# A change to a kernel

A Trainium2 kernel in Tile. Each change is traced through the code before it is run; then its result is given, and at the end why.

## The inputs

From the reference program:

~~~python
D_MODEL = 1024
BATCH = 1
SEQ = 2048
DEPTH = 1
D_MIX = D_MODEL
N_GROUPS = 4
GROUP = D_MIX // N_GROUPS
HEAD_DIM = 64
LRU_BLOCKS = GROUP // HEAD_DIM
LRU_BLOCK_DIM = GROUP // LRU_BLOCKS
LRU_CONV = 4
LRU_C = 8.0
SC_CONV = 3
FOX_HEADS = GROUP // HEAD_DIM
NSA_HEADS = GROUP // HEAD_DIM
CMP_LEN = 32
CMP_STRIDE = 16
CMP_HIDDEN = 128
SLC_BLOCK = 64
SLC_TOPK = 16
WINDOW = 512
Q_BLOCK = 128
REL_BUCKETS = 32
REL_MAX_DIST = 128
D_FF = ((8 * D_MODEL // 3 + 255) // 256) * 256
NEG_INF = -1e30
BIG = 1e30
RMS_EPS = 1e-6
C_LRU_X = 0
C_LRU_G = C_LRU_X + GROUP
C_SC_B = C_LRU_G + GROUP
C_SC_C = C_SC_B + GROUP
C_SC_X = C_SC_C + GROUP
C_FOX_Q = C_SC_X + GROUP
C_FOX_K = C_FOX_Q + GROUP
C_FOX_V = C_FOX_K + GROUP
C_FOX_F = C_FOX_V + GROUP
C_NSA_Q = C_FOX_F + FOX_HEADS
C_NSA_KV = C_NSA_Q + GROUP
C_NSA_G = C_NSA_KV + 6 * HEAD_DIM
N_IN = C_NSA_G + 3 * NSA_HEADS
kernel_name = "hymba_style_hybrid_lru_conv_fox_nsa"
_drawn_inputs = setup_inputs
def setup_inputs(seed: int = 0) -> dict:
    key = jax.random.key(seed)
    ks = jax.random.split(key, 24)
    f32 = jnp.float32
    nl = DEPTH
    def nrm(k, shape, scale):
        return jax.random.normal(k, shape, f32) * scale
    u = jax.random.uniform(ks[7], (nl, GROUP), f32, 0.9, 0.999)
    return {
        'x': jax.random.normal(ks[0], (BATCH, SEQ, D_MODEL), f32),
        'norm_mix': 1.0 + nrm(ks[1], (nl, D_MODEL), 0.02),
        'w_in': nrm(ks[2], (nl, D_MODEL, N_IN), D_MODEL ** -0.5),
        'lru_conv_w': nrm(ks[3], (nl, LRU_CONV, GROUP), LRU_CONV ** -0.5),
        'lru_conv_b': nrm(ks[4], (nl, GROUP), 0.02),
        'lru_w_gates': nrm(ks[5], (nl, 2, LRU_BLOCKS, LRU_BLOCK_DIM, LRU_BLOCK_DIM), LRU_BLOCK_DIM ** -0.5),
        'lru_b_gates': nrm(ks[6], (nl, 2, GROUP), 0.02),
        'lru_lambda': jnp.log(u) - jnp.log1p(-u),
        'sc_conv_w': nrm(ks[8], (nl, SC_CONV, GROUP), SC_CONV ** -0.5),
        'fox_f_bias': 3.0 + nrm(ks[9], (nl, FOX_HEADS), 0.1),
        'fox_qk_norm': 1.0 + nrm(ks[10], (nl, 2, HEAD_DIM), 0.02),
        'nsa_qk_norm': 1.0 + nrm(ks[11], (nl, 4, HEAD_DIM), 0.02),
        'nsa_cmp_pos': nrm(ks[12], (nl, 2, CMP_LEN, HEAD_DIM), 0.1),
        'nsa_cmp_w1': nrm(ks[13], (nl, 2, CMP_LEN, HEAD_DIM, CMP_HIDDEN), (CMP_LEN * HEAD_DIM) ** -0.5),
        'nsa_cmp_w2': nrm(ks[14], (nl, 2, CMP_HIDDEN, HEAD_DIM), CMP_HIDDEN ** -0.5),
        'nsa_gate_bias': nrm(ks[15], (nl, 3 * NSA_HEADS), 0.02),
        'rel_bias': nrm(ks[16], (REL_BUCKETS, NSA_HEADS), 0.2),
        'out_norm': 1.0 + nrm(ks[17], (nl, N_GROUPS, GROUP), 0.02),
        'w_out': nrm(ks[18], (nl, D_MIX, D_MODEL), D_MIX ** -0.5),
        'norm_ffn': 1.0 + nrm(ks[19], (nl, D_MODEL), 0.02),
        'w_gate_up': nrm(ks[20], (nl, D_MODEL, 2 * D_FF), D_MODEL ** -0.5),
        'w_down': nrm(ks[21], (nl, D_FF, D_MODEL), D_FF ** -0.5),
    }
def setup_inputs(seed=0):
    import zlib
    import numpy as np
    out = dict(_drawn_inputs(seed))
    spreads = {}
    factors = {'lru_b_gates': 8.0,
     'fox_f_bias': 39.216,
     'fox_qk_norm': 6.906,
     'nsa_qk_norm': 7.197,
     'nsa_gate_bias': 8.0,
     'out_norm': 3.703,
     'norm_ffn': 5.117,
     'rel_bias': 4.051}
    for name, (base, spread) in spreads.items():
        noise = np.random.default_rng([zlib.crc32(name.encode()), seed]).standard_normal(out[name].shape)
        drawn = base * np.exp(spread * noise) if base else spread * noise
        out[name] = __import__('jax').numpy.asarray(drawn.astype(out[name].dtype))
    for name, factor in factors.items():
        out[name] = (out[name] * factor).astype(out[name].dtype)
    return out
~~~

## The kernel

This version passes the check below. Parts that the changes do not touch are left out, as marked.

~~~python
import itertools
import math
from contextlib import ExitStack
import numpy as np
import concourse.bass as bass
import concourse.tile as tile
from concourse import mybir
from concourse.masks import make_identity
from concourse._compat import with_exitstack
F32 = mybir.dt.float32
F32R = mybir.dt.float32r
AF = mybir.ActivationFunctionType
# ... lines 13 to 15 left out
T = 2048
D = 1024
NT = T // 128
KD = D // 128
G = 256
DFF = 2816
NF = DFF // 128
# ... lines 23 to 31 left out
R_FQ, R_FK, R_NQ, R_KC, R_KSW, R_POS = 46, 47, 48, 49, 50, 51
# ... lines 33 to 58 left out
    def __init__(self, engine, time, key, fn, after=(), take=(), use=(), more=0.0, then=None):
        self.engine, self.time, self.key, self.fn, self.then = engine, time, key, fn, then
# ... lines 61 to 69 left out
class Plan:
# ... lines 71 to 95 left out
    def run(self):
        while True:
            best = None
            for engine, ops in self.cand.items():
                starts = [(t, op) for op in ops for t in (self.start_of(op),) if t is not None]
                if starts:
                    t0 = min(t for t, _ in starts)
                    t, op = min(((t, op) for t, op in starts if t <= t0 + SLACK), key=lambda x: (x[1].key, x[0]))
                    if best is None or t0 < best[0]:
                        best = t0, t, op
            if best is None:
                break
            _, t, op = best
            self.cand[op.engine].remove(op)
            op.start, op.end = t, t + op.time
            self.free[op.engine] = op.end
            self.order.append(op)
            if op.then:
                op.then(op)
            for b in op.take:
                b.ring.taken.append(b)
            for b in op.use:
                b.left -= 1
                b.end = max(b.end, op.end + op.more)
            for n in op.next:
                n.left -= 1
                lag = 0.0 if n.engine == op.engine == "PE" else AFTER.get(op.engine, 0.0) + BEFORE.get(n.engine, 0.0)
                n.ready = max(n.ready, op.end + op.more + lag)
                if n.left == 0:
                    self.cand.setdefault(n.engine, []).append(n)
        assert len(self.order) == self.count, "operations wait for each other"
        for op in sorted(self.order, key=lambda op: op.start):
            op.fn()
# ... lines 129 to 133 left out
def f(ap):
    return ap.bitcast(F32)
@with_exitstack
def kernel_body(ctx, tc, x, norm_mix, w_in, lru_conv_w, lru_conv_b, lru_w_gates, lru_b_gates,
# ... lines 138 to 141 left out
    PE, ACT, DVE, POOL, SP = nc.tensor, nc.scalar, nc.vector, nc.gpsimd, nc.sync
    x2, out2 = x[0], out[0]
    w_in2, w_out2, wgu, wdn = w_in[0], w_out[0], w_gate_up[0], w_down[0]
    const = ctx.enter_context(tc.tile_pool(name="const", bufs=1, reuse_waits="tile"))
    dram = ctx.enter_context(tc.tile_pool(name="dram", bufs=1, space=DRAM))
# ... lines 147 to 151 left out
    xf_d = [dram.tile([7, KD // 2, 128, 512], F32, name=f"xf_d{b}") for b in range(2)]
    hf_d = [[dram.tile([7, 128, 512], F32, name=f"hf_d{b}_{k}") for k in range(NF // 2)] for b in range(2)]
    tw_d = [dram.tile([4, 128, 512], F32, name=f"tw_d{k}") for k in range(NF // 2)]
# ... lines 155 to 162 left out
    held = BC.enter_context(tc.tile_pool(name="held", bufs=1, reuse_waits="tile"))
# ... lines 164 to 173 left out
        PE.matmul(ps, ah, bh, start=start, stop=False)
        PE.matmul(ps, ah, bl, start=False, stop=False)
        PE.matmul(ps, al, bh, start=False, stop=stop)
    def log1p(acc, e, z, s):
        DVE.tensor_scalar(acc, e, 2.0, None, op0=OP.add)
# ... lines 179 to 185 left out
        DVE.scalar_tensor_tensor(acc, acc, 2.0, z, op0=OP.mult, op1=OP.mult)
    def newton(r, ms, tmp):
        DVE.scalar_tensor_tensor(tmp, ms, EPS, r, op0=OP.add, op1=OP.mult)
        DVE.scalar_tensor_tensor(tmp, tmp, -0.5, r, op0=OP.mult, op1=OP.mult)
        DVE.scalar_tensor_tensor(r, tmp, 1.5, r, op0=OP.add, op1=OP.mult)
    def rstd(dst, ssq, tmp, mean):
        DVE.tensor_scalar(ssq, ssq, mean, None, op0=OP.mult)
# ... lines 193 to 195 left out
    with ExitStack() as A:
        xp = A.enter_context(tc.tile_pool(name="xp", bufs=1, reuse_waits="tile"))
        tri = xp.tile([128, 128], F32, name="tri")
        DVE.memset(tri, 1.0)
        POOL.affine_select(tri, tri, pattern=[[1, 128]], compare_op=OP.is_ge, fill=0.0, base=0, channel_multiplier=-1)
        flg = xp.tile([128, NT, 16], F32, name="flg")
        xh, xl = [], []
        for b in range(4):
            xh.append(xp.tile([128, KD, 512], F32R, name=f"xh{b}"))
            xl.append(xp.tile([128, KD, 512], F32R, name=f"xl{b}"))
        wk = A.enter_context(tc.tile_pool(name="wk", bufs=1, reuse_waits="tile"))
        def wload(pool, name, ui):
            raw = pool.tile([128, KD, 128], F32, name="wraw", tag=name, bufs=2)
# ... lines 209 to 223 left out
        with ExitStack() as A1:
            wj = A1.enter_context(tc.tile_pool(name="wj", bufs=1, reuse_waits="tile"))
            s1 = A1.enter_context(tc.tile_pool(name="s1", bufs=1, reuse_waits="tile"))
            xs = A1.enter_context(ExitStack())
            xs_pool = xs.enter_context(tc.tile_pool(name="xs", bufs=4, reuse_waits="tile"))
# ... lines 229 to 231 left out
            xt = {}
            def load_x(i):
                xt[i] = xs_pool.tile([128, D], F32, name="xt")
# ... lines 235 to 242 left out
            def wchunk(g, q):
                raw = s1.tile([128, 2, 512], F32, name="raw", bufs=2)
# ... lines 245 to 296 left out
            def x_block(b):
                step = 1 if b == 0 else 4
# ... lines 299 to 313 left out
            def rows(g, t):
# ... lines 315 to 328 left out
            def qk_done(g, t, z):
# ... lines 330 to 340 left out
                def turn():
# ... lines 342 to 344 left out
                    hl = s1.tile([128, 2, 512], F32R, name="hl", tag="e2", bufs=2)
                    parts = [(0, 256, qgain[:, 0:1]), (256, 512, col(R_FK))] if g == 0 else \
# ... lines 347 to 356 left out
            ws = {}
# ... lines 358 to 387 left out
        wr = A.enter_context(tc.tile_pool(name="wr", bufs=2, reuse_waits="tile"))
        with ExitStack() as A2:
            tm = A2.enter_context(tc.tile_pool(name="tm", bufs=2, reuse_waits="tile"))
# ... lines 391 to 393 left out
            psk = A2.enter_context(tc.tile_pool(name="psk", bufs=1, space=PSUM, reuse_waits="tile"))
# ... lines 395 to 397 left out
            def drain():
                todo = later[:]
                del later[:]
                for fn in todo:
                    fn()
# ... lines 403 to 412 left out
            def y_out(g, c, j, y, sq):
# ... lines 414 to 417 left out
                def sums():
# ... lines 419 to 426 left out
                hl = tm.tile([128, 2, 512], F32R, name="hl")
# ... lines 428 to 457 left out
            def compress():
                for i in range(2):
# ... lines 460 to 464 left out
                    hp = psk.tile([128, 512], F32, name="kps")
# ... lines 466 to 500 left out
            def fox_decay():
# ... lines 502 to 512 left out
                on = t1.tile([128, 128], F32, name="on", tag="hg")
# ... lines 514 to 516 left out
                def sums():
# ... lines 518 to 528 left out
            def lru_setup():
                DVE.memset(wg, 0.0)
                for c in range(2):
                    for g in range(2):
                        for hh in range(2):
                            hs = slice(hh * 64, (hh + 1) * 64)
# ... lines 535 to 563 left out
            def lrux_block(c, zx, j):
# ... lines 565 to 570 left out
                ACT.copy(xr[:, 3:515], zx)
# ... lines 572 to 577 left out
                def fin():
# ... lines 579 to 583 left out
                    it = tm.tile([128, 2, 512], F32, name="it", tag="hl")
# ... lines 585 to 598 left out
                later.append(fin)
            def lrug_block(c, zg, j):
# ... lines 601 to 609 left out
                later.append(fin)
            def scx_block(c, z, j):
                if j == 0:
                    newfull(f"u{c}")
                ACT.copy(full[f"u{c}"][:, j * 512:(j + 1) * 512], z)
            def scc_block(c, z, j):
                tt = tm.tile([128, 516], F32, name="tt", tag="a")
                if j == 0:
                    DVE.memset(tt[:, 0:2], 0.0)
                else:
                    DVE.tensor_copy(tt[:, 0:2], state["tt"][:, 512:514])
                state["tt"] = tt
                js = slice(j * 512, (j + 1) * 512)
                u = full[f"u{c}"][:, js]
                DVE.tensor_mul(tt[:, 2:514], z, u)
                DVE.tensor_scalar(u, tt[:, 2:514], col(R_SCW + 4 + c), None, op0=OP.mult)
                for k in (1, 0):
                    DVE.scalar_tensor_tensor(u, tt[:, k:k + 512], col(R_SCW + 2 * k + c), u, op0=OP.mult,
                                             op1=OP.add)
            def scb_block(c, z, j):
                js = slice(j * 512, (j + 1) * 512)
# ... lines 631 to 635 left out
                later.append(fin)
# ... lines 637 to 647 left out
            wos = [(k, n) for k in range(KD) for n in range(2)]
            raws = {2: wload(wr, "wraw", 2)}
            for ui, j in steps:
                fn, arg = units[ui]
                if fn is scx_block and arg == 0 and j == 0:
                    bias_tables()
                z = proj(ws[ui], j)
# ... lines 655 to 658 left out
                if j == 3:
                    if ui + 2 < len(units):
                        ws[ui + 2] = wsplit(raws.pop(ui + 2), ui + 2)
                    if ui + 3 < len(units):
                        raws[ui + 3] = wload(wr, "wraw", ui + 3)
                if ui > 4 and wos:
                    wo_prep(*wos.pop(0))
                drain()
                fn(arg, z, j)
            drain()
            drain()
# ... lines 670 to 672 left out
    yc = yo.tile([128, NT, 256], F32, name="yc")
    yd = yo.tile([128, NT, 256], F32, name="yd")
    with ExitStack() as B:
# ... lines 676 to 687 left out
        B.enter_context(tc.manual_schedule(engines={mybir.EngineType.PE, mybir.EngineType.Activation,
                                                    mybir.EngineType.DVE, mybir.EngineType.Pool,
                                                    mybir.EngineType.SP}))
# ... lines 691 to 696 left out
        def buf(name):
# ... lines 698 to 719 left out
        POOL.affine_select(cf, cf, pattern=[[-1, 128]], compare_op=OP.is_ge, fill=BIG, base=0, channel_multiplier=1)
        POOL.tensor_copy(cm, cf)
        POOL.tensor_copy(identr, ident)
        def tables():
# ... lines 724 to 744 left out
            for engine, key, time, fn in (("Pool", 0, 2.2, base), ("SP", 1, 2.0, load), ("Pool", 4, 2.2, skewed),
                                          ("Pool", 5, 0.5, blocks)):
                op = add(engine, time, key, fn, after=[op] if op else [], more=3.0 if fn is load else 0.0)
            return op
        tabop = tables()
        class Load:
            def __init__(self, name, key, shape, pool, tag, parts, seconds):
                self.buf = buf(name)
                def fn():
                    self.tile = pool.tile(shape, F32R, name=tag, tag=tag)
                    for dst, src in parts(f(self.tile)):
                        SP.dma_start(dst, src)
                self.op = add("SP", 0.5, key, fn, take=[self.buf], more=seconds)
        def load_k(ft, half, key):
            hs = slice(half * 64, (half + 1) * 64)
            return Load("k", key, [128, T], kk, "k",
                        lambda k: [(k[0:64], qk_d[ft, 0, hs, :]), (k[64:128], qk_d[ft, 1, hs, :])], 4.0)
        def load_v(i, key):
            return Load("v", key, [128, NT, 128], kv, "v",
                        lambda v: [(v, v_d[i].rearrange("(t p) d -> p t d", p=128))], 5.0)
        def load_q(ft, half, b, n, key, name="q", pool=qp, tag="q"):
            hs = slice(half * 64, (half + 1) * 64)
            src = qk_d[ft][:, hs, b * n:(b + 1) * n].rearrange("a p t -> p a t")
            return Load(name, key, [128, 2, n], pool, tag, lambda q: [(q[0:64], src), (q[64:128], src)], 4.0)
        def split(key, tp, turn, tpb, sel):
            phb, plb, pfb = buf("ph"), buf("pl"), buf("pf")
            def new(x, dt=F32R):
                tp[x] = pq.tile([128, 2, 256], dt, name=x, tag=x, bufs=NPF if x == "pf" else NPH)
            def first():
                x = "ph" if tp["way"] == 0 else "pf"
                new(x, F32 if tp["way"] else F32R)
                for ix, _ in sel:
                    ACT.copy(tp[x][ix], tp["tp"][ix])
                if tp["way"] == 2:
                    new("ph")
                    ACT.copy(tp["ph"], tp["tp"])
            def second():
                if tp["way"] == 1:
                    new("ph")
                    DVE.tensor_copy(tp["ph"], tp["pf"])
                elif tp["way"] == 0:
                    new("pl")
                    for ix, _ in sel:
                        DVE.tensor_sub(tp["pl"][ix], tp["tp"][ix], f(tp["ph"][ix]))
            def third():
                if tp["way"]:
                    new("pl")
                    POOL.tensor_sub(tp["pl"], tp["pf"], f(tp["ph"]))
            a = add("Activation", sum(0.05 + 0.00083 * n for _, n in sel), key, first, take=[pfb], use=[tpb], after=[turn])
            d = add("DVE", 0.34, key, second, take=[phb], use=[pfb, tpb], after=[a])
            p = add("Pool", 1.23, key, third, take=[plb], use=[pfb, phb], after=[d])
            def choose(op):
                d.time = sum(0.07 + 0.00104 * n for _, n in sel)
                ways = [dict(Activation=a.time, DVE=d.time)]
                if len(sel) == 1 and sel[0][1] == 512 and plan.pool < POOLED:
                    ways += [dict(Activation=a.time, DVE=0.34), dict(Activation=2 * a.time)]
# ... lines 801 to 817 left out
        def to_rows(key, c, oc, o, ob_in, last, r, y, new, rop, before):
            obb, tpb, tb = buf("ob"), buf("tp"), buf("t")
            def copy():
                c["ob"] = sm.tile([128, 256], F32, name="ob", tag="ob", bufs=4)
                ACT.copy(c["ob"], oc[o])
# ... lines 823 to 833 left out
            def fold():
                t = c["t"]
                if new:
# ... lines 837 to 840 left out
            def choose(op):
                way["act"] = plan.best(op, [dict(DVE=0.34), dict(Activation=0.34)])
                if way["act"]:
                    d.engine = "Activation"
            way = {}
            a = add("Activation", 0.27, key, copy, take=[obb], use=[ob_in], after=[last])
            p = add("PE", 0.22, key, turn, take=[tpb], use=[obb], after=[a], then=choose)
            d = add("DVE", 0.34, key + 1, scale, take=[tb], use=[tpb], after=[p, rop])
            return add("Pool", 0.42 if new else 0.94, key + 1, fold, use=[tb], after=[d] + before)
# ... lines 850 to 852 left out
        def add_unit(u, s0):
# ... lines 854 to 859 left out
            for a in range(2):
# ... lines 861 to 863 left out
                pads.append(pad)
                if u["near"] and w == 5:
                    parts = [(0, 3), (3, 2)]
                else:
                    cuts = sorted({0, w} | set(range(4 - pad, w, 4)))
                    parts = [(p, x - p) for p, x in zip(cuts, cuts[1:])]
                order += [(n, a, p, pw, w) for n, (p, pw) in enumerate(parts)]
                for x in range(0, w + pad, 8):
                    P[a][x // 8] = buf("P")
                if u["sel"] and qt >= 8:
# ... lines 874 to 878 left out
                    bb = buf("bt")
                    prev["bt"] = [add("Pool", 1.23, lead - 1, both, take=[bb],
                                      after=[tabop, selop[qt]] + prev["bt"])]
                    summed.append((bb, prev["bt"][0]))
            lastT = [None, None]
            for n, a, p, pw, w in sorted(order):
# ... lines 885 to 890 left out
                Sb = buf("S")
                def score(a=a, qt=qt, b0=b0, pw=pw, m=m, more=more, n=n):
                    S = c["S", a, n] = pss.tile([128, 512], F32, name="S", tag="S")
                    qs = slice((qt % 4) * 128, (qt % 4) * 128 + 128)
# ... lines 895 to 912 left out
                S = add("PE", 0.107 * (max(m, 2) + len(more)), lead + n * 0.01, score, take=[Sb],
                        use=[u["k"].buf, u["q"].buf],
# ... lines 915 to 923 left out
                if p + pw == w:
                    for x in P[a]:
# ... lines 926 to 932 left out
                        exps[a][x] = add("Activation", exp_time(c1 - c0), s0 - ELEAD + 0.1 * x, expo, use=[P[a][x]],
                                         after=[lastT[a]])
            def recip():
                r = c["r"] = sm.tile([128, 2], F32, name="r", tag="r")
                DVE.reciprocal(r, c["sum"][:, 0])
                if u["gate"] is not None:
                    DVE.tensor_mul(r, r, gates[:, q0:q0 + 2, u["gate"]])
            def sums():
# ... lines 941 to 944 left out
            if len(allx) > 2:
                allx = [add("Pool", 0.15 * (len(allx) - 2), s0, sums, after=allx)]
# ... lines 947 to 949 left out
            rop = add("DVE", 0.1 if u["gate"] is None else 0.35, s0 + len(groups) - 1, recip, after=allx)
            ob = buf("o")
            for gi, g in enumerate(groups):
                s = s0 + gi
                tpb = buf("tp")
                cells = [(si, a, sl[a] - los[a] + pads[a]) for si, sl in enumerate(g) for a in range(2) if sl[a] is not None]
# ... lines 956 to 961 left out
                used = sorted({(a, kt // 8) for _, a, kt in cells})
                runs = []
                for si, sl in enumerate(g):
                    if sl[0] == sl[1]:
                        runs.append((si, sl[0], slice(0, 256)))
                    else:
                        runs += [(si, sl[a], slice(a * 128, (a + 1) * 128)) for a in range(2) if sl[a] is not None]
                A = slice(None)
                if len(g) == 2 and g[1][0] is not None:
                    sel = [((A, A, A), 512)]
                else:
                    sel = [((A, si, A), 256) if sl[0] is not None else ((A, si, slice(128, 256)), 128)
                           for si, sl in enumerate(g)]
                last = gi == len(groups) - 1
                def pv(runs=runs, tp=tp, gi=gi, last=last):
                    if gi == 0:
                        c["o"] = obank[:, next(turns) % 2]
                    todo = [(si, kt, cs, x) for si, kt, cs in runs for x in ("ph", "pl")]
                    for i, (si, kt, cs, x) in enumerate(todo):
                        PE.matmul(c["o"][:, cs], u["v"].tile[:, kt, :], tp[x][:, si, cs], start=gi == 0 and i == 0,
# ... lines 982 to 985 left out
                phb, plb, done = split(s, tp, tr, tpb, sel)
                prev["pv"] = [add("PE", 0.214 * len(runs), s - 0.5, pv,
                                  take=[] if gi else [ob], use=[u["v"].buf, phb, plb] + ([ob] if gi else []),
                                  after=done + [u["v"].op] + prev["pv"])]
            to_rows(s, c, c, "o", ob, prev["pv"][0], lambda: c["r"], u["y"][:, q0:q0 + 2, h * 64:(h + 1) * 64], u["new"],
                    rop, [] if u["new"] else [yops[u["pair"], h]])
# ... lines 992 to 995 left out
        def fox_units(s):
            for h in range(4):
# ... lines 998 to 1002 left out
                for g in range(4):
                    tpb = buf("tp")
                    cb.append(buf(("c", g)))
# ... lines 1006 to 1011 left out
                    def copy(g=g, crow=crow):
                        ACT.copy(crow[g], crow["tp", g])
                    key = s - LEAD - 4 + g
                    p = add("PE", 0.434, key, turn, take=[tpb, cb[-1]])
                    cops.append(add("Activation", 0.48, key, copy, use=[tpb, cb[-1]], after=[p]))
                for p in range(8):
                    if p and p % 2 == 0:
                        q = load_q(h // 2, h % 2, p // 2, 512, s - LEAD - 12)
                    u = dict(pair=p, lo=lambda qt: 0, q=q, k=k, v=v, h=h, y=yc, new=True, gate=None, near=False, sel=False,
# ... lines 1021 to 1032 left out
        def nsa_units(s):
# ... lines 1034 to 1036 left out
            for early in (True, False):
                for h in range(4):
                    for p in range(8) if early else range(4, 8):
                        if p % 2 == 0:
                            q = load_q(4 + h // 2, h % 2, p // 2, 512, s - LEAD - 12)
                        if (p < 4) == early:
                            u = dict(pair=p, lo=lambda qt: 0, q=q, k=ks, v=vs, h=h, y=yd, new=False, gate=4 + h,
# ... lines 1044 to 1048 left out
                        if early:
                            u = dict(pair=p, lo=lambda qt: max(qt - 4, 0), q=q, k=kw, v=vw, h=h, y=yd, new=False,
                                     gate=8 + h, near=True, sel=False,
# ... lines 1052 to 1056 left out
        def add_cmp(p, s):
            q0 = 2 * p
            qs = [load_q(4 + h // 2, h % 2, p, 256, s - 10, ("qc", h), cp, f"qc{h}") for h in range(4)]
            Pb = buf("Pc")
# ... lines 1061 to 1063 left out
            for a in range(2):
                for g in range(2):
                    Sb = buf("S")
                    def score(a=a, g=g):
                        if a == g == 0:
                            for n in ("sums", "rr", "rg", "mn", "th"):
# ... lines 1070 to 1083 left out
                    def expo(a=a, g=g):
                        for h in (2 * g, 2 * g + 1):
                            P = c["P"][:, a, h]
                            ACT.activation(P, P, AF.Exp, bias=c["mn"][:, a, h:h + 1], scale=-1.0,
                                           accum_out=c["sums"][:, a, h:h + 1])
                    key = s + 2 * a + g
                    S = add("PE", 0.43, key, score, take=[Sb], use=[qs[2 * g].buf, qs[2 * g + 1].buf],
# ... lines 1091 to 1095 left out
                    exps.append(add("Activation", 0.77, key, expo, use=[Pb], after=[b]))
            def norm():
                DVE.tensor_scalar(c["rr"], c["sums"], TINY, None, op0=OP.max)
                DVE.reciprocal(c["rr"], c["rr"])
                DVE.tensor_mul(c["rg"], c["rr"], gates[:, q0:q0 + 2, 0:4])
                if p >= 4:
                    DVE.tensor_scalar(c["th"], c["sums"], TINY, None, op0=OP.mult)
            rop = add("DVE", 0.7, s + 6, norm, after=exps)
            for g in range(2):
                tpb = buf("tp")
# ... lines 1106 to 1112 left out
                phb, plb, done = split(s + 8 + 3 * g, tp, tr, tpb, [((slice(None),) * 3, 512)])
                for i in range(2):
                    h = 2 * g + i
                    ob = buf("tp")
# ... lines 1117 to 1125 left out
            for a in range(2):
                pb = buf("ps")
                prevop = None
                for h in range(4):
# ... lines 1130 to 1141 left out
                    tb = buf("tm")
                    prevop = add("DVE", 0.2, key, keep, take=[tb], use=[Pb], after=[rop] + ([prevop] if h else []))
                    prevop = add("Pool", 0.45, key, weigh, take=[pb] if h == 0 else [], use=[tb, Pb], after=[prevop])
                    if h:
                        prevop = add("Pool", 0.42, key, gather, use=[tb, pb], after=[prevop])
                selop[q0 + a] = add("DVE", 2.5, s + 16 + 2 * a, lambda a=a: select(q0 + a, c["ps", a]), use=[pb],
                                    after=[prevop])
        def select(qt, ps):
            v = [ps[:, i:i + 125:4] for i in range(5)]
            a = cp.tile([128, 32], F32, name="sa")
            b = cp.tile([128, 32], F32, name="sb", tag="sb")
            DVE.tensor_add(a, v[1], v[2])
            DVE.tensor_add(a, a, v[3])
            DVE.tensor_add(b, v[0], v[4])
            DVE.tensor_scalar(b, b, 16.0, None, op0=OP.mult)
            DVE.scalar_tensor_tensor(a, a, 32.0, b, op0=OP.mult, op1=OP.add)
            w = slice(31 - 2 * qt, 63 - 2 * qt)
            DVE.tensor_max(a, a, sf[:, w])
            DVE.tensor_tensor(a, a, sc[:, w], op=OP.min)
            DVE.memset(a[:, 0:1], BIG)
            m = cp.tile([128, 2, 8], F32, name="m8", tag="m8")
            DVE.max(m[:, 0], a)
            DVE.match_replace(b, m[:, 0], a, -3e38)
            DVE.max(m[:, 1], b)
            DVE.match_replace(a, m[:, 1], b, -3e38)
            DVE.tensor_scalar(selm[:, qt - 8], a, -2e38, BIG, op0=OP.is_gt, op1=OP.mult)
        s0 = 0
        for p in range(8):
            add_cmp(p, 14 + SIDE * p)
        nsa_units(fox_units(0))
        plan.run()
        if stop == "B":
            return dict(yc=yc, yd=yd, selm=selm)
    HK = KD // 2
    HT = T // 2
# ... lines 1177 to 1183 stand in the diff
    def x_factor(half, i, x, pool, tag, bufs):
        parts = []
        for k in (0, 2):
            raw = pool.tile([128, 2, 512], F32, name="xraw", tag=tag, bufs=bufs)
            SP.dma_start(raw, xf_d[half][i, k:k + 2].rearrange("k p t -> p k t"))
            parts.append(raw)
        yield
        for k, raw in zip((0, 2), parts):
            ACT.copy(x[0][:, k:k + 2], raw)
            DVE.tensor_sub(x[1][:, k:k + 2], raw, f(x[0][:, k:k + 2]))
        yield
    def to_factors(t, xo, y, s, sub):
        half, j = t // 8, t % 4
        to = xf_d[half][:, :, :, j * 128:(j + 1) * 128]
        def store(i, n, src):
            SP.dma_start(to[i:i + n].rearrange("c k p t -> p (c k) t"), src)
        if t // 4 % 2 == 0:
            store(A11, 2, xo)
            return
        SP.dma_start(y, to[A11:A11 + 2].rearrange("c k p t -> p (c k) t"))
        s1, s2 = s[:, 0:HK], s[:, HK:KD]
        sub.tensor_add(s1, xo[:, 0:HK], xo[:, HK:KD])
        store(A22, 1, xo[:, HK:KD])
        sub.tensor_sub(s2, s1, y[:, 0:HK])
        store(S1, 2, s)
        sub.tensor_sub(xo[:, 0:HK], y[:, 0:HK], xo[:, 0:HK])
        store(S3, 1, xo[:, 0:HK])
        sub.tensor_sub(y[:, HK:KD], y[:, HK:KD], s2)
        store(S4, 1, y[:, HK:KD])
    with ExitStack() as C:
        w0 = C.enter_context(tc.tile_pool(name="w0", bufs=1, reuse_waits="tile"))
        mp = C.enter_context(tc.tile_pool(name="mp", bufs=2, reuse_waits="tile"))
        xc = C.enter_context(tc.tile_pool(name="xc", bufs=3, reuse_waits="tile"))
# ... lines 1217 to 1220 left out
        def load_w(pool, n):
            ws = []
            for a in range(2):
                ws.append(pool.tile([128, KD, 512], F32R, name=f"wo{a}"))
            for k in range(0, KD, 4):
                for a in range(2):
                    SP.dma_start(f(ws[a][:, k:k + 4]),
                                 wo_d[n, a, k * 128:(k + 4) * 128].rearrange("(k p) c -> p k c", p=128))
            return ws
        def mixed(t):
            ts = slice(t * 128, (t + 1) * 128)
            m = [mp.tile([128, KD, 128], F32R, name=f"m{a}") for a in "hl"]
            for a in range(2):
                SP.dma_start(f(m[a][:, 0:4]), m_d[:, a, :, ts].rearrange("k p t -> p k t"))
            m.append(xc.tile([128, D], F32, name="xt2"))
# ... lines 1236 to 1244 left out
            for k in range(4, KD):
# ... lines 1246 to 1249 left out
        def wout(t, m):
            xt = m[2]
            for n in range(2):
                ns = slice(n * 512, (n + 1) * 512)
                for g in range(4):
# ... lines 1255 to 1257 left out
                    DVE.scalar_tensor_tensor(xt[:, ns], px, ssg[:, t, g, 2:3], xt[:, ns], op0=OP.mult, op1=OP.add)
            SP.dma_start(x1_d[t * 128:(t + 1) * 128, :], xt)
        def norm(t, xt):
            junk = xc.tile([128, D], F32, name="junkx", bufs=1)
            ACT.activation(junk, xt, AF.Square, accum_out=ssx[:, t, 0:1])
            rstd(ssx[:, t, 2:3], ssx[:, t, 0:1], ssx[:, t, 1:2], 1.0 / D)
        def flip(t, xt):
            xo = xc.tile([128, KD, 128], F32, name="xo", bufs=2)
            for k in range(KD):
                if k % 4 == 0:
                    tp = psn.tile([128, 4, 128], F32, name="xp")
                PE.transpose(tp[:, k % 4], xt[:, k * 128:(k + 1) * 128], ident)
                if k % 4 == 3:
                    for i in range(k - 3, k + 1):
                        ACT.activation(xo[:, i], tp[:, i % 4], AF.Copy, scale=col(R_FFN + i))
            y = s = None
            if t // 4 % 2:
                y = xc.tile([128, KD, 128], F32, name="xy", bufs=1)
                s = xc.tile([128, KD, 128], F32, name="xsum", bufs=1)
            to_factors(t, xo, y, s, POOL)
        wo = [load_w(w0, 0)]
        nxt = mixed(0)
        wo.append(load_w(w1, 1))
        x0 = {i: x_tiles(xda, i) for i in EARLY}
        todo = [x_factor(0, i, x0[i], xc, "xraw", 2) for i in EARLY]
        m = None
        for t in range(NT):
            old, m = m if t < NT - 1 else None, nxt
            if t + 1 < NT:
                nxt = mixed(t + 1)
            if old:
                ACT.activation(old[2], old[2], AF.Copy, scale=ssx[:, t - 1, 2:3])
            wout(t, m)
            if old:
                flip(t - 1, old[2])
            if t + 1 < NT:
                norm(t, m[2])
            if t >= 9 and todo:
                try:
                    next(todo[0])
                except StopIteration:
                    todo.pop(0)
                    if todo:
                        next(todo[0])
        for g in todo:
            for _ in g:
                pass
    BC.close()
    if stop == "C":
        return dict(x1=x1_d)
# ... lines 1308 to 1370 stand in the diff
            def product(p, w, a, first):
                for k in range(HK):
                    wh, wl = (v[:, k] for v in ws[w])
                    xh, xl = x[a][0][:, k], x[a][1][:, k]
                    PE.matmul(p, wh, xh, start=first and k == 0, stop=False, skip_group_check=True)
                    PE.matmul(p, wl, xh, start=False, stop=False, skip_group_check=True)
                    PE.matmul(p, wh, xl, start=False, stop=k == HK - 1, skip_group_check=True)
            def bank():
                return psg.tile([128, 512], F32, name="gu")
# ... lines 1380 to 1426 stand in the diff
            if t == NT - 1:
                ACT.activation(xo, xt, AF.Square, accum_out=ssx[:, t, 0:1])
# ... lines 1429 to 1435 stand in the diff
                    k = k0 + i
                    PE.transpose(tp[:, i * 128:(i + 1) * 128], xt[:, k * 128:(k + 1) * 128], ident)
# ... lines 1438 to 1446 stand in the diff
                    next(todo[0])
                    return
                except StopIteration:
                    todo.pop(0)
        def drain(todo):
            while todo:
                run(todo)
        seq = [(b, s, a) for b in range(2) for s in range(NSET) for a in range(2)]
        raws, gu = {}, {}
# ... lines 1456 to 1500 stand in the diff
        br = Ex.enter_context(tc.tile_pool(name="br", bufs=8, reuse_waits="tile"))
        bh = Ex.enter_context(tc.tile_pool(name="bh", bufs=NSET + 4, reuse_waits="tile"))
        up = Ex.enter_context(tc.tile_pool(name="up", bufs=1, reuse_waits="tile"))
        xq = Ex.enter_context(tc.tile_pool(name="xq", bufs=2, reuse_waits="tile"))
        psd = Ex.enter_context(tc.tile_pool(name="psd", bufs=1, space=PSUM, reuse_waits="tile"))
        def block(c, n):
# ... lines 1507 to 1514 stand in the diff
            araw[i, b, k] = ar.tile([128, 512], F32, name="araw")
            SP.dma_start(araw[i, b, k], hf_d[b][k][prods[i][0]])
        def split_a(i, b, k):
            raw = araw.pop((i, b, k))
            t = [ah.tile([128, 512], F32R, name=f"a{x}") for x in "hl"]
            ACT.copy(t[0], raw)
            DVE.tensor_sub(t[1], raw, f(t[0]))
            asplit[i, b, k] = t
        def load_b(i, k):
            braw[i, k] = br.tile([128, 512], F32, name="braw")
            SP.dma_start(braw[i, k], prods[i][1](k))
        def split_b(i, k):
            raw = braw.pop((i, k))
            t = [bh.tile([128, 512], F32R, name=f"b{x}") for x in "hl"]
            ACT.copy(t[0], raw)
            POOL.tensor_sub(t[1], raw, f(t[0]))
            bsplit[i, k] = t
        def rows_of(b, r, j):
            r0 = b * HT + r * 512 + j * 128
            return slice(r0, r0 + 128)
        def finish(b, r, n, ps, t, js=range(4)):
            ns = slice(n * 512, (n + 1) * 512)
            if js.start == 0:
                out_t[b] = xq.tile([128, 4, 512], F32, name="xq")
                for j in range(4):
                    SP.dma_start(out_t[b][:, j], x1_d[rows_of(b, r, j), ns])
            for j in js:
                x = out_t[b][:, j]
                if t is not None:
# ... lines 1544 to 1550 left out
        for k in range(NSET):
# ... lines 1552 to 1556 left out
        for n, (i, b, k) in enumerate(flat):
# ... lines 1558 to 1561 left out
            if i == 0 and b == 0:
                if k + 8 < NSET:
                    load_b(0, k + 8)
                if k + 4 < NSET:
                    split_b(0, k + 4)
            if i < 6:
                if b == 0 and k >= 3:
                    load_b(i + 1, k - 3)
                if b == 1:
                    if k + 8 < NSET:
# ... lines 1572 to 1575 left out
            a, w = asplit.pop((i, b, k)), bsplit[i, k]
            for j in range(4):
                ts = slice(j * 128, (j + 1) * 128)
                first, stop_ = k == 0 and i not in (1, 6), k == NSET - 1
# ... lines 1580 to 1583 left out
            if k < NSET - 1:
                continue
            if i == 0:
                u[b] = up.tile([128, 4, 512], F32, name=f"u{b}")
                for j in range(4):
                    ACT.copy(u[b][:, j], ps[b][j])
# ... lines 1590 to 1608 left out
def kernel(**inputs):
# ... lines 1610 to 1616 left out
    for name in _INS:
        a = _np.ascontiguousarray(inputs[name])
        arrays[f"in_{name}_dram"] = a
        args.append(nc.dram_tensor(f"in_{name}_dram", a.shape, _mybir.dt.from_np(a.dtype), kind="ExternalInput").ap())
    for i, (shape, dtype) in enumerate(_OUTS):
        dt = _mybir.dt.from_np(_np.dtype(dtype))
        args.append(nc.dram_tensor(f"out_{i}_dram", shape, dt, kind="ExternalOutput").ap())
# ... lines 1624 to 1628 left out
~~~

## The check

Each version is built for the chip and then run in the instruction-level simulator with its race detector on. The run must end, and the outputs must be finite and agree with the reference within bounds. A version can fail by a data race, a semaphore race, a deadlock, NaN or inf, wrong values, a read of memory that it has not written, or a refusal by the build. The simulator fills memory that was never written with NaN and refuses most reads of bytes that still belong to an earlier tile. Tile gives a tile its slot at its first write; tiles of one tag take their slots in the order in which the code first writes them, while other ready work may be reordered; a deadlock over slots is found when the kernel is built. The race detector takes semaphore waits and drains, with what follows from them, as order. Queue order serves between TensorE's matmuls and transposes, except in the row-tile case below; on another engine it does not order a compute instruction's write after an earlier compute instruction's read, whatever the distance. It also counts as data races, when nothing orders them, two engines on one PSUM bank and 32-partition quadrant, reads included; two matmuls from different row tiles of one tiling mode into one bank and quadrant; and two Pool instructions in which different Q7 cores both read or both write the same 16 partitions, the cores being counted from each operand's start partition. A wait on an engine's compute instruction covers its earlier compute instructions. Most reads of SBUF or PSUM bytes last written under another tensor's name are refused, padding included.

## Change 1, to the kernel above

~~~diff
--- before.py
+++ after.py
@@ -1177,7 +1177,7 @@
     NSET = NF // 2
     A11, A12, A22, S1, S2, S3, S4 = range(7)
     EARLY = (A11, S2, S1)
-    LATE = (S3, A12, A22, S4)
+    LATE = (S3, A12, S4, A22)
     xda = ctx.enter_context(tc.tile_pool(name="xda", bufs=1, side="right", reuse_waits="tile"))
     def x_tiles(pool, i):
         return [pool.tile([128, HK, 512], F32R, name=f"x{a}{i}") for a in "hl"]
@@ -1308,63 +1308,75 @@
     with ExitStack() as Dx:
         rw = Dx.enter_context(tc.tile_pool(name="rw", bufs=1, reuse_waits="tile"))
         gw = Dx.enter_context(tc.tile_pool(name="gw", bufs=10, reuse_waits="tile"))
+        sd = Dx.enter_context(tc.tile_pool(name="sd", bufs=2, reuse_waits="tile"))
         xdb = Dx.enter_context(tc.tile_pool(name="xdb", bufs=1, reuse_waits="tile"))
-        hp = Dx.enter_context(tc.tile_pool(name="hp", bufs=2, reuse_waits="tile"))
+        hp = Dx.enter_context(tc.tile_pool(name="hp", bufs=3, reuse_waits="tile"))
         psg = Dx.enter_context(tc.tile_pool(name="psg", bufs=7, space=PSUM, reuse_waits="tile"))
         pst = Dx.enter_context(tc.tile_pool(name="pst3", bufs=1, space=PSUM, reuse_waits="tile"))
-        def raw_tile(name):
-            return rw.tile([128, 1024], F32, name=name, tag="raw", bufs=4)
+        Dx.enter_context(tc.manual_schedule(engines={mybir.EngineType.PE, mybir.EngineType.Activation,
+                                                     mybir.EngineType.DVE, mybir.EngineType.Pool,
+                                                     mybir.EngineType.SP}))
+        tts = [rw.tile([128, 2, HK, 128], F32, name="tt") for _ in range(1)]
         def load_gu(s, a):
             c0 = a * DFF + s * 256
             raws = []
             for c in range(2):
-                raw = raw_tile("guraw").rearrange("p (k c) -> p k c", k=HK)
+                raw = rw.tile([128, HK, 256], F32, name="guraw", bufs=4)
                 SP.dma_start(raw, wgu[c * 512:(c + 1) * 512, c0:c0 + 256].rearrange("(k p) c -> p k c", p=128))
                 raws.append(raw)
             return raws
         def split(src, sub):
-            g = [gw.tile([128, HK, 128], F32R, name=f"g{a}") for a in "hl"]
-            ACT.copy(g[0], src)
-            sub.tensor_sub(g[1], src, f(g[0]))
-            return g
+            g = gw.tile([128, 2, HK, 128], F32R, name="g")
+            ACT.copy(g[:, 0], src)
+            sub.tensor_sub(g[:, 1], src, f(g[:, 0]))
+            return g[:, 0], g[:, 1]
         def prep_gu(raws, ws):
             b11, b12, b21, b22 = raws[0][:, :, :128], raws[0][:, :, 128:], raws[1][:, :, :128], raws[1][:, :, 128:]
-            tt = rw.tile([128, 2, HK, 128], F32, name="tt", tag="tt", bufs=1)
+            tt = tts[0]
             ws["B11"] = split(b11, POOL)
             DVE.tensor_sub(tt[:, 0], b12, b11)
             DVE.tensor_sub(tt[:, 1], b22, tt[:, 0])
             yield
-            ws["T2"] = split(tt[:, 1], POOL)
-            yield
-            ws["T1"] = split(tt[:, 0], POOL)
+            ws["T2"] = split(tt[:, 1], DVE)
+            yield
+            ws["T1"] = split(tt[:, 0], DVE)
+            yield
             DVE.tensor_sub(b12, b22, b12)
-            yield
-            ws["T3"] = split(b12, POOL)
+            ws["T3"] = split(b12, DVE)
             yield
             ws["B21"] = split(b21, POOL)
-            DVE.tensor_sub(b21, b21, tt[:, 1])
-            yield
-            ws["T4"] = split(b21, DVE)
-            yield
+            yield
+            DVE.tensor_sub(tt[:, 0], b21, tt[:, 1])
             ws["B22"] = split(b22, POOL)
             yield
+            ws["T4"] = split(tt[:, 0], DVE)
+            yield
         def prep_tw(k):
-            raws = []
-            for c in range(2):
-                raw = raw_tile("dnraw")
-                SP.dma_start(raw, wdn[(2 * k + c) * 128:(2 * k + c + 1) * 128, :])
-                raws.append(raw)
-            yield
-            b11, b12, b21, b22 = [r[:, n * 512:(n + 1) * 512] for r in raws for n in range(2)]
-            tt = rw.tile([128, 2, 512], F32, name="ttd", tag="tt", bufs=1)
-            POOL.tensor_sub(tt[:, 0], b12, b11)
-            POOL.tensor_sub(tt[:, 1], b22, tt[:, 0])
-            SP.dma_start(tw_d[k][0:2].rearrange("i p c -> p i c"), tt)
-            yield
-            POOL.tensor_sub(b12, b22, b12)
-            POOL.tensor_sub(b21, b21, tt[:, 1])
-            SP.dma_start(tw_d[k][2], b12)
-            SP.dma_start(tw_d[k][3], b21)
+            for n in range(2):
+                cs = slice(n * 256, n * 256 + 256)
+                raw = sd.tile([128, 2, 2, 256], F32, name="dnraw", tag="side")
+                for c in range(2):
+                    SP.dma_start(raw[:, c], wdn[(2 * k + c) * 128:(2 * k + c + 1) * 128, :].rearrange(
+                        "p (n c) -> p n c", n=2)[:, :, cs])
+                yield
+                b11, b12, b21, b22 = raw[:, 0, 0], raw[:, 0, 1], raw[:, 1, 0], raw[:, 1, 1]
+                POOL.tensor_sub(b11, b12, b11)
+                POOL.tensor_sub(b12, b22, b12)
+                yield
+                POOL.tensor_sub(b22, b22, b11)
+                POOL.tensor_sub(b21, b21, b22)
+                yield
+                SP.dma_start(tw_d[k][:, :, cs].rearrange("i p c -> p i c"), raw.rearrange("p c n i -> p (c n) i"))
+        def x_parts(half, i, x):
+            parts = []
+            for k in (0, 2):
+                raw = sd.tile([128, 2, 512], F32, name="xraw", tag="side")
+                SP.dma_start(raw, xf_d[half][i, k:k + 2].rearrange("k p t -> p k t"))
+                parts.append(raw)
+            yield
+            for k, raw, sub in zip((0, 2), parts, (DVE, POOL)):
+                ACT.copy(x[0][:, k:k + 2], raw)
+                sub.tensor_sub(x[1][:, k:k + 2], raw, f(x[0][:, k:k + 2]))
             yield
         def gate_up(x, ws, gate, step):
             ev = hp.tile([128, 4, 512], F32, name="gate" if gate is None else "up", tag="ev")
@@ -1380,47 +1392,60 @@
             p1 = bank()
             product(p1, "B11", A11, True)
             ACT.copy(ev[:, 0], p1)
-            step(A11)
+            step(0)
             p6 = bank()
             product(p6, "T2", S2, True)
             DVE.tensor_add(ev[:, 1], p6, ev[:, 0])
-            step(S2)
+            step(1)
             p5 = bank()
             product(p5, "T1", S1, True)
             ACT.copy(ev[:, 3], p5)
-            step(S1)
+            step(2)
             p7 = bank()
             product(p7, "T3", S3, True)
             DVE.tensor_add(ev[:, 2], p7, ev[:, 1])
-            step(S3)
+            step(3)
             product(p1, "B21", A12, False)
             if gate is None:
                 ACT.activation(ev[:, 0], p1, AF.Silu)
+            else:
+                DVE.tensor_mul(gate[:, 0], p1, gate[:, 0])
             DVE.tensor_add(ev[:, 3], ev[:, 2], ev[:, 3])
-            step(A12)
+            if gate is not None:
+                DVE.tensor_mul(gate[:, 3], gate[:, 3], ev[:, 3])
+            step(4)
+            product(p5, "B22", S4, False)
+            DVE.tensor_add(ev[:, 2], p5, ev[:, 1])
+            if gate is None:
+                ACT.activation(ev[:, 2:], ev[:, 2:], AF.Silu)
+            else:
+                DVE.tensor_mul(gate[:, 2], gate[:, 2], ev[:, 2])
+            step(5)
             product(p7, "T4", A22, False)
-            DVE.tensor_add(ev[:, 2], p7, ev[:, 1])
-            step(A22)
-            product(p5, "B22", S4, False)
-            DVE.tensor_add(ev[:, 1], p5, ev[:, 1])
+            DVE.tensor_add(ev[:, 1], p7, ev[:, 1])
             if gate is None:
-                ACT.activation(ev[:, 1:], ev[:, 1:], AF.Silu)
-                step(S4)
-                return ev
-            hs = hp.tile([128, 7, 512], F32, name="hs", tag="hs", bufs=1)
-            DVE.tensor_mul(hs[:, A11], p1, gate[:, 0])
-            DVE.tensor_mul(hs[:, A12], gate[:, 1], ev[:, 1])
-            DVE.tensor_mul(gate[:, 2], gate[:, 2], ev[:, 2])
-            DVE.tensor_mul(hs[:, A22], gate[:, 3], ev[:, 3])
-            DVE.tensor_add(hs[:, S1], gate[:, 2], hs[:, A22])
-            DVE.tensor_sub(hs[:, S2], hs[:, S1], hs[:, A11])
-            DVE.tensor_sub(hs[:, S3], hs[:, A11], gate[:, 2])
-            DVE.tensor_sub(hs[:, S4], hs[:, A12], hs[:, S2])
-            step(S4)
-            return hs
+                ACT.activation(ev[:, 1], ev[:, 1], AF.Silu)
+            else:
+                DVE.tensor_mul(gate[:, 1], gate[:, 1], ev[:, 1])
+            step(6)
+            return ev
+        def hidden(b, s, h, t):
+            yield
+            DVE.tensor_add(t[:, 0], h[:, 1], h[:, 3])
+            DVE.tensor_sub(t[:, 1], t[:, 0], h[:, 0])
+            yield
+            DVE.tensor_sub(t[:, 2], h[:, 0], h[:, 1])
+            DVE.tensor_sub(t[:, 3], h[:, 2], t[:, 1])
+            yield
+            yield
+            to = hf_d[b][s]
+            SP.dma_start(to[A11], h[:, 0])
+            SP.dma_start(to[A12:A22 + 1].rearrange("i p t -> p i t"), h[:, 2:4])
+            SP.dma_start(to[S1:S4 + 1].rearrange("i p t -> p i t"), t)
+            yield
         def last_rows(t):
-            buf = hp.tile([128, 3, 1024], F32, name="rows", tag="hs", bufs=1)
-            xt, xo, y = [buf[:, i] for i in range(3)]
+            buf = hp.tile([128, 2, 1024], F32, name="rows", tag="ev")
+            xt, xo = buf[:, 0], buf[:, 1]
             SP.dma_start(xt, x1_d[t * 128:(t + 1) * 128, :])
             yield
             yield
@@ -1429,7 +1454,7 @@
                 rstd(ssx[:, t, 2:3], ssx[:, t, 0:1], ssx[:, t, 1:2], 1.0 / D)
             ACT.activation(xt, xt, AF.Copy, scale=ssx[:, t, 2:3])
             yield
-            xo, y, s = [b.rearrange("p (k t) -> p k t", t=128) for b in (xo, y, xt)]
+            xo, s = [b.rearrange("p (k t) -> p k t", t=128) for b in (xo, xt)]
             for k0 in (0, 4):
                 tp = pst.tile([128, 512], F32, name="tpl")
                 for i in range(4):
@@ -1438,9 +1463,8 @@
                 for i in range(4):
                     ACT.activation(xo[:, k0 + i], tp[:, i * 128:(i + 1) * 128], AF.Copy, scale=col(R_FFN + k0 + i))
                 yield
-            to_factors(t, xo, y, s, POOL)
-            yield
-        preps, side = [], []
+            to_factors(t, xo, sd.tile([128, KD, 128], F32, name="xy", tag="side"), s, POOL)
+            yield
         def run(todo):
             while todo:
                 try:
@@ -1456,45 +1480,51 @@
         for q in seq[:2]:
             raws[q] = load_gu(*q[1:])
         gu[seq[0]] = {}
-        preps.append(prep_gu(raws.pop(seq[0]), gu[seq[0]]))
+        preps, side, late, sums = [prep_gu(raws.pop(seq[0]), gu[seq[0]])], [], [], []
         drain(preps)
         x = dict(x0)
         for i in LATE:
             x[i] = x_tiles(xdb, i)
-            side.append(x_factor(0, i, x[i], rw, "raw", 4))
-        run(side)
+            late.append(x_parts(0, i, x[i]))
+        run(late)
+        run(late)
         new = {}
         for n, q in enumerate(seq):
             b, s, a = q
             last = b == 0 and s == NSET - 1 and a == 1
-            def step(i):
+            def step(j):
+                run(sums)
                 run(preps)
                 run(side)
                 if n == 0:
-                    run(side)
+                    run(late)
+                    run(late)
                 if last:
+                    i = (A11, S2, S1, S3, A12, S4, A22)[j]
                     new[i] = x_tiles(xda if i in EARLY else xdb, i)
-                    for _ in x_factor(1, i, new[i], rw, "raw", 4):
+                    for _ in x_parts(1, i, new[i]):
                         pass
             if n + 2 < len(seq):
                 raws[seq[n + 2]] = load_gu(*seq[n + 2][1:])
             if n + 1 < len(seq):
                 gu[seq[n + 1]] = {}
                 preps.append(prep_gu(raws.pop(seq[n + 1]), gu[seq[n + 1]]))
-            if b == 0 and a == 0:
-                if s in (1, 2):
-                    side.append(last_rows(NT - 3 + s))
-            if b == 0 and a == 1:
-                side.append(prep_tw(s))
+            if b == 0 and a == 1 and s in (1, 2):
+                side.append(last_rows(NT - 3 + s))
+            if b == 0 and a == 0 and s:
+                side.append(prep_tw(s - 1))
+            if b == 1 and a == 0 and s == 2:
+                side.append(prep_tw(NSET - 1))
             if a == 0:
                 gate = gate_up(x, gu.pop(q), None, step)
             else:
-                hs = gate_up(x, gu.pop(q), gate, step)
-                SP.dma_start(hf_d[b][s].rearrange("i p t -> p i t"), hs)
+                sums.append(hidden(b, s, gate, gate_up(x, gu.pop(q), gate, step)))
             drain(preps)
             drain(side)
+            drain(late)
             if last:
                 x = new
+        drain(sums)
     with ExitStack() as Ex:
         ar = Ex.enter_context(tc.tile_pool(name="ar", bufs=6, reuse_waits="tile"))
         ah = Ex.enter_context(tc.tile_pool(name="ah", bufs=4, reuse_waits="tile"))
@@ -1507,8 +1537,8 @@
             return lambda k: wdn[(2 * k + c) * 128:(2 * k + c + 1) * 128, n * 512:(n + 1) * 512]
         def total(i):
             return lambda k: tw_d[k][i]
-        prods = [(A11, block(0, 0)), (A12, block(1, 0)), (S2, total(1)), (S1, total(0)), (S4, block(1, 1)),
-                 (S3, total(2)), (A22, total(3))]
+        prods = [(A11, block(0, 0)), (A12, block(1, 0)), (S2, total(3)), (S1, total(0)), (S4, block(1, 1)),
+                 (S3, total(1)), (A22, total(2))]
         flat = [(i, b, k) for i in range(7) for b in range(2) for k in range(NSET)]
         araw, asplit, braw, bsplit = {}, {}, {}, {}
         def load_a(i, b, k):
~~~

### Trace

1. Hunks in order.
 - `LATE`: A22 and S4 swapped.
 - Pools: new `sd` (bufs 2), `hp` bufs 2→3, `manual_schedule` over five engines, one persistent `tt`, `guraw` as its own tag (bufs 4), and `g` as one [128,2,4,128] tile instead of `gh`/`gl`.
 - `prep_gu`: T4 now goes into `tt[:, 0]`; B22 is split before T4.
 - `prep_tw`: two column halves, in place, with `tw_d` planes in a new order.
 - `x_parts` on tag "side".
 - `gate_up`: B22·S4 before T4·A22, gating in place. `hs` is gone and `hidden` is new.
 - `last_rows`: tag "ev", with `y` on "side".
 - The `seq` loop: lists `late` and `sums`, and moved side work.
 - `prods`: indices of `total`.

2. Space, in bytes per partition.
 - Old: `rw` 16384+4096, `gw` 2·10·2048=40960, `xdb` 8·8192=65536, `hp` 2·8192+14336=30720. Sum 157696.
 - New: 20480, `gw` 10·4096=40960, `sd` 8192, `xdb` 65536, `hp` 24576. Sum 159744, which is 2048 more.
 - With `xda` at 6·8192=49152 the sum is 208896. The Trainium skill gives about 208 KiB usable, so about 3,900 remain for `const`.
 - The tiles of `const` are declared in left-out lines. The visible tenants are small: `ident` 512, a column table of somewhat over 52 words, `ssx` under 1 KiB. The total cannot be closed, but nothing printed exceeds it. PSUM is unchanged at 7+1 banks.

3. Are the `tw_d` planes consistent with `prods`? In `prep_tw`, `b11 = b12-b11` (T1), `b12 = b22-b12` (T3), `b22 = b22-b11` (T2), `b21 = b21-b22` (T4). Each source is still original where it must be: b12 is read for T1 before T3 overwrites it, and b22 is read for T3 before T2 overwrites it. Flattened by `(c n)` the planes are T1, T3, T4, T2. `prods` takes S2→`total(3)`=T2, S1→0=T1, S3→1=T3, A22→2=T4. Shapes: each load writes [128,2,256], and the store is [128,4,256] on both sides; c stride 512 and n stride 256 merge. n=0 and n=1 cover all 512 columns. Closed.

4. `prep_gu`. After the T1 split has read `tt[:, 0]`, `DVE.tensor_sub(tt[:, 0], b21, tt[:, 1])` writes T4, with T2 still in `tt[:, 1]`; old T4 was also b21−T2. b12 is overwritten only after both `tt` lines have used it. The next trip's write of the persistent tile follows its readers in program order, and Tile tracks WAR within a tile, same engine included. `split` returns two APs [128,4,128], which `product` slices with `v[:, k]`. Closed.

5. `gate_up` algebra. Before step 4, ev1=P1+P6=U2 and ev2=U2+T3·S3=U3; then ev3=U3+P5 is C22. New ev2 = p5+ev1, p5 holding T1·S1+B22·S4: that is C12, formerly in slot 1. New ev1 = p7+ev1 is C21, formerly slot 2. Silu runs on ev0, on ev[2:] after both are final, and on ev1 last; ev1 is still raw when C12 reads it. For the up half, the four products land in `gate` at the same indices. Each `DVE.tensor_mul` with p1 has just one PSUM input.

6. `hidden(b, s, gate, up)`: t0=h1+h3 (A21+A22=S1), t1=S1−A11, t2=A11−A21, t3=A12−S2. Old `hs` held the same with A21 in `gate[:, 2]` and A12 in index 1. Stores: A11 from h0; rows 1..2 from h[2:4]=A12,A22; rows 3..6 from t. All seven planes are written. Overwriting the up tile is ordered after its multiplications by Tile's tracking.

7. Accumulation in banks: p1, p5 and p7 each start once (`first=True`) and resume with `start=False` in their own banks, as each bank holds one group. The PSUM page says a matmul without `first_mm` adds where the bit is set, and engine reads do not alter bits. The B22/T4 swap just exchanges which bank resumes first. A call uses four banks; the next takes three unused ones and one whose last read was earlier. Closed.

8. Slots of "ev" (3), in program order, all engines now fixed. n=0 gate0, n=1 up0, n=2 gate1. In n=2 `hidden` yields at step 0, adds at 1, subtracts at 2, idles at 3, and emits DMAs at 4. n=3: up1 is first written after those DMAs, and `last_rows(14)` takes the other freed slot at step 0. The steps finish it inside n=3. n=4: gate2 is first written before step 0, while gate1 and up1 still await `hidden`; only the rows slot is free.

9. Would strict rotation send gate2 to gate1's slot and deadlock? The old code answers that.
 - Its "raw" tag (4) was first written gu0a,b, gu1a,b, S3's x1,x2, gu2a,b, A12's x3,x4, A22's x5. Under rotation x5 would take gu2a.
 - gu2a is released only after the T3 split of sequence 2, which is `gh` tile 17. That follows tile 15, whose slot under rotation is tile 5, T4 of sequence 0.
 - That tile is released by T4·A22 in n=0, which needs x5. This is a cycle, yet the version passes.
 So any free slot serves, in line with allocation from a free pool, and gate2 gets the rows slot. n=5 repeats this with row 15; n=6 likewise. Closed.

10. Slots of "side" (2). Before the loop S3 loads and splits. n=0 step 0: A12 loads, splits; step 1: S4; step 2: A22. First uses are step-4, -5 and -6 products, each later. `prep_tw` runs in a=0 calls with s≥1: load, two subtraction steps, store plus second load, and so on, ending at step 6. `last_rows` takes one tile in n=3 and n=5. k=0..9 come from s=1..10, and k=10 from b=1, s=2. In n=21 `side` is empty and each step takes two tiles. Closed.

11. The other tags. `guraw`: `load_gu` for n+2 follows the drain of the prep for n, so two slots are free. `g`: after product B11 six are live, and each step adds one while each product frees one, under 10. `x` tiles (bufs 1) in n=21: the tuple `(A11, S2, S1, S3, A12, S4, A22)[j]` matches the product order, so each new tile follows the old one's last matmul. `xf_d[1]` is complete by n=5. Every wait therefore points backwards in program order; no queue cycle appears, `SP` included.

12. First reads. `xy` is filled by its whole-tile DMA before `sub.tensor_sub(s2, s1, y[:, 0:HK])`. In `rows`, xt is loaded and both halves of xo are written before stores; s reuses xt after the transposes and is written before `store(S1, 2, s)`. Pool touches only SBUF from partition 0. `drain(sums)` stores the last hidden block before `Ex` reads `hf_d`.

13. Weighing. No wrong plane, missing write or cyclic slot was found. The riskiest new access is gate2's first write in n=4 beside the live gate1 and up1, closed by the end of `last_rows` within n=3 with free-slot allocation. Left over are the `const` total and the builder's handling of manual order. The forecast is a pass.

Verdict before the run: it passes the check (chance of passing: 83 in 100).

### Result

The version passed the check. It also gave the right result on a Trainium2 chip.

## Why change 1 passed

A near version deadlocked:

~~~text
DeadlockException: Deadlock detected!
Tile rows_17798 (needed by I-17799, InstDMACopy from kernel.py::1449) is waiting for a slot of tag 'ev' of pool 'hp' (bufs=3); all of that tag's slots are held by gate_17481, gate_17778, up_17633.
If the tiles on a line above must be live at the same time, raise bufs= for their tag or give some of them another tag.
  line 1655, in kernel: with _tile.TileContext(nc) as tc:
~~~

From that version to this one:

~~~diff
--- before.py
+++ after.py
@@ -1510,10 +1510,9 @@
                 gu[seq[n + 1]] = {}
                 preps.append(prep_gu(raws.pop(seq[n + 1]), gu[seq[n + 1]]))
-            if b == 0 and a == 0:
-                if s in (1, 2):
-                    side.append(last_rows(NT - 3 + s))
-            if b == 0 and a == 1 and s < NSET - 1:
-                side.append(prep_tw(s))
-            if b == 1 and s == 2 and a == 0:
+            if b == 0 and a == 1 and s in (1, 2):
+                side.append(last_rows(NT - 3 + s))
+            if b == 0 and a == 0 and s:
+                side.append(prep_tw(s - 1))
+            if b == 1 and a == 0 and s == 2:
                 side.append(prep_tw(NSET - 1))
             if a == 0:
~~~

The tight place is tag `ev` of pool `hp`, with three slots for `gate`, `up` and the new `rows` tile. Since `hidden` reads `gate` and `up` until its stores, both survive into the next call. Its yields put those stores at step 4.

In call n=2, `gate0`, `up0` and `gate1` fill all three slots. The near version appended `last_rows` under `b == 0 and a == 0` with `s in (1, 2)`, so its load `SP.dma_start(xt, ...)` was issued at step 0 of such a call. The slots it needs are freed by `hidden`'s stores, later on the same `SP` queue, which `manual_schedule` keeps in written order. The message fits: `rows_17798` waits while `gate_17481`, `up_17633` and `gate_17778` hold everything.

This version uses `b == 0 and a == 1 and s in (1, 2)`. By n=3 the stores of n=2 have been issued, so only `gate1` and `up1` are held and `rows` gets the third slot. Its use ends within that call, before `gate2` is first written in n=4. Row 15 repeats this in n=5.

The kernel before the change gave the rows tile tag `hs`, outside `ev`. The deciding rule comes from the message and Tile's slot allocation: a first write waits for a free slot, and where `manual_schedule` keeps a queue in written order, the release must not lie behind it on the same queue.

The trace in hindsight. Step 8 decided it: the stores of `hidden` fall at step 4 of n=2, and the rows tile first appears in n=3. It counted the three slots correctly, though step 13 named `gate2` in n=4 as the riskiest new access, whereas the near version broke at the rows load. One detail is false: step 4 says that both `tt` lines use b12, but only the first reads it, since the second reads b22 and `tt[:, 0]`; the order it needs still holds. The sums of 157696, 159744 and 208896 bytes recount. Step 2 left the `const` total open because of left-out lines; the successful build settles that it fits. Step 9 inferred free-slot allocation from the passing code; this pass agrees with it, and the message lists holders rather than a rotation.

To carry over. When a side task borrows a slot from a tag whose tiles outlive their call, list the tiles live at its first write and check that the releasing instruction does not come later on the queue that issues that write.
